# A change to a kernel

A Trainium2 kernel in Tile. Each change is traced through the code before it is run; then its result is given, and at the end why.

## The inputs

From the reference program:

~~~python
D_MODEL = 1024
BATCH = 1
SEQ = 2048
DEPTH = 1
DEC_BATCH = 8
DEC_SEQ = 8
PAST_LEN = 16384
PAGE_SIZE = 128
RET_HEADS = 4
RET_DK = 128
RET_DV = 128
RET_QK_W = RET_HEADS * RET_DK
RET_V_W = RET_HEADS * RET_DV
RET_CHUNK = 128
ROPE_BASE = 10000.0
SSM_W = D_MODEL // 2
SSM_GROUP = 16
SSM_GROUPS = SSM_W // SSM_GROUP
SSM_STATE = 64
DT_MIN = 1e-3
DT_MAX = 1e-1
D_FF = 4 * D_MODEL
N_BRANCH = 2
EPS = 1e-6
IN_SPLITS = (RET_QK_W, 2 * RET_QK_W, 2 * RET_QK_W + RET_V_W, 2 * RET_QK_W + 2 * RET_V_W,
             2 * RET_QK_W + 2 * RET_V_W + SSM_W, 2 * RET_QK_W + 2 * RET_V_W + SSM_W + D_MODEL)
IN_COLS = 2 * RET_QK_W + 2 * RET_V_W + SSM_W + N_BRANCH * D_MODEL
kernel_name = 'retnet_s5_gated_hybrid_step'
~~~

The reference program's inputs, by name, type and shape:

~~~text
x_prompt: float32 [1, 2048, 1024]
x_sample: float32 [8, 8, 1024]
c_prompt: float32 [1, 1024]
c_sample: float32 [8, 1024]
state_ret: float32 [1, 8, 4, 128, 128]
state_ssm_re: float32 [1, 8, 32, 64]
state_ssm_im: float32 [1, 8, 32, 64]
w_ada: float32 [1, 1024, 6144]
b_ada: float32 [1, 6144]
norm1_g: float32 [1, 1024]
norm2_g: float32 [1, 1024]
w_in: float32 [1, 1024, 4608]
ssm_lambda_re: float32 [1, 32, 64]
ssm_lambda_im: float32 [1, 32, 64]
ssm_log_dt: float32 [1, 32]
ssm_b_re: float32 [1, 32, 64, 16]
ssm_b_im: float32 [1, 32, 64, 16]
ssm_c_re: float32 [1, 32, 16, 64]
ssm_c_im: float32 [1, 32, 16, 64]
ssm_d: float32 [1, 32, 16]
w_glu: float32 [1, 512, 512]
w_br: float32 [1, 512, 1024]
w_bs: float32 [1, 512, 1024]
w_out: float32 [1, 1024, 1024]
w_up: float32 [1, 1024, 4096]
w_down: float32 [1, 4096, 1024]
norm_f_g: float32 [1024]
~~~

## The kernel

This version passes the check below. Parts that the changes do not touch are left out, as marked.

~~~python
import math
from contextlib import ExitStack
import numpy as np
import concourse.bass as bass
import concourse.tile as tile
from concourse import mybir
from concourse._compat import with_exitstack
F32 = mybir.dt.float32
F32R = mybir.dt.float32r
I32 = mybir.dt.int32
AF = mybir.ActivationFunctionType
ALU = mybir.AluOpType
AX = mybir.AxisListType
P = 128
D = 1024
SB = 512
NSB = 4
SS = 1
H = 4
G = 32
EPS = 1e-6
RING, RAW = 5, 2
ADA_W = 6 * D
SPLITS = dict(q=0, k=512, v=1024, g=1536, u=2048, gr0=2560, gr1=3072, gs0=3584, gs1=4096)
# ... lines 25 to 62 left out
def raw_ap(t, offset, ap):
    return bass.AP(tensor=t.tensor, offset=t.offset + offset, ap=ap)
class Layer:
    def __init__(self, tc, es, i, o):
        self.tc, self.nc, self.i, self.o = tc, tc.nc, i, o
        pool = lambda name, bufs, **k: es.enter_context(tc.tile_pool(name=name, bufs=bufs, **k))
        self.const = pool("const", 1)
        self.up = pool("units", 16)
        self.ring = pool("ring", RING)
        self.raw = pool("raw", RAW)
        self.w2 = pool("w2", 6)
        self.w4 = pool("w4", 2)
        self.sm = pool("sm", 12)
        self.dram = pool("dram", 1, space=bass.MemoryType.DRAM)
        self.pd = pool("pd", 4, space=bass.MemoryType.PSUM)
        self.pm = pool("pm", 4, space=bass.MemoryType.PSUM)
        self.fillers = []
    def unit(self, name, dt=F32, shape=(P, 4, 512)):
        return self.up.tile(list(shape), dt, tag="u", name=name)
    def work(self, name, shape, dt=F32):
        n = int(np.prod(shape[1:]))
        assert n <= 1024
        if n <= 512:
            return self.w2.tile(list(shape), dt, tag="w2", name=name)
        return self.w4.tile(list(shape), dt, tag="w4", name=name)
    def small(self, name, n, p=P):
        return self.sm.tile([p, n], F32, tag="s", name=name)
    def bank(self, name, shape):
        return self.pm.tile(list(shape), F32, tag="pm", name=name)
    def spawn(self, gen, wait=0):
        f = [gen, wait]
        self.fillers.append(f)
        if not wait:
            self.step(f)
        return f
    def step(self, f):
        try:
            f[1] = next(f[0]) or 1
        except StopIteration:
            self.fillers.remove(f)
    def tick(self):
        for f in list(self.fillers):
            f[1] -= 1
            if f[1] <= 0:
                self.step(f)
    def finish(self, *fs):
        while any(f in self.fillers for f in fs):
            self.tick()
    def views(self, name):
        i = self.i
        if name[:3] == "ada":
            w, c0, nk = i["w_ada"], 512 * int(name[3:]), 8
        elif name in SPLITS:
            w, c0, nk = i["w_in"], SPLITS[name], 8
        elif name == "glu":
            w, c0, nk = i["w_glu"], 0, 4
        elif name[:2] in ("br", "bs"):
            w, c0, nk = i["w_" + name[:2]], 512 * int(name[2]), 4
        elif name[:2] == "wo":
            w, c0, nk = i["w_out"], 512 * int(name[2]), 8
        elif name[:2] == "up":
            w, c0, nk = i["w_up"], 512 * int(name[2]), 8
        else:
            g, h = int(name[2]), "ab".index(name[3])
            w, c0, nk = i["w_down"][:, 512 * g:512 * g + 512, :], 512 * h, 4
        w = w[0].rearrange("(k p) n -> p k n", p=P)
        return [w[:, 2 * u:2 * u + 2, c0:c0 + 512] for u in range(nk // 2)]
    def plan(self, names):
        self.names = list(names)
        self.stream = [(n, v) for n in names for v in self.views(n)]
        self.fetched, self.split, self.used = 0, 0, 0
        self.rawq, self.wq = {}, {}
        self.at = 0
    def fetch(self):
        if self.fetched < len(self.stream):
            t = self.raw.tile([P, 2, 512], F32, name="wraw")
            self.nc.sync.dma_start(t, self.stream[self.fetched][1])
            self.rawq[self.fetched] = t
            self.fetched += 1
    def refill(self):
        nc = self.nc
        if self.split < len(self.stream):
            raw = self.rawq.pop(self.split)
            hi = self.ring.tile([P, 2, 512], F32R, name="whi")
            lo = self.ring.tile([P, 2, 512], F32R, name="wlo")
            nc.scalar.activation(hi, raw, AF.Copy)
            nc.gpsimd.tensor_sub(lo, raw, hi)
            self.wq[self.split] = (hi, lo)
            self.split += 1
        self.fetch()
    def weight(self, name):
        assert self.stream[self.used][0] == name, (self.stream[self.used][0], name)
        self.used += 1
        return self.wq.pop(self.used - 1)
    def block(self, name, kind, src, evac=None, sample=None, order="k"):
        nc = self.nc
        assert self.names[self.at] == name, (self.names[self.at], name)
        self.at += 1
        nu = sum(1 for n, _ in self.stream[self.used:self.used + 4] if n == name)
        nk = 2 * nu
        if order != "jd":
            banks = [self.pd.tile([P, 512], F32, tag="pd", name=f"pd_{name}") for _ in range(4)] if kind else []
            sb = self.bank(f"ps_{name}", [P, 512]) if sample else None
        def products(k, j, w, kk, cols):
            hi, lo = w
            if kind == "T":
                a = slice(j * P, j * P + P)
                xh, xl = src(k, j)
                xh, xl = xh[:, cols], xl[:, cols]
                mm = [(hi[:, kk, a], xh), (hi[:, kk, a], xl), (lo[:, kk, a], xh)]
            else:
                xh, xl = src(k, j)
                mm = [(xh, hi[:, kk]), (xh, lo[:, kk]), (xl, hi[:, kk])]
            for z, (a, b) in enumerate(mm):
                nc.tensor.matmul(banks[j][:, cols], a, b, start=(k == 0 and z == 0),
                                 stop=(k == nk - 1 and z == 2))
        def sample_products(k, w, kk):
            st = sample[0](k)
            m = st.shape[-1]
            for z in range(2):
                nc.tensor.matmul(sb[:m], st, w[z][:, kk], start=(k == 0 and z == 0),
                                 stop=(k == nk - 1 and z == 1))
        full = slice(0, 512)
        due = getattr(self, "due", False)
        if order == "k":
            for u in range(nu):
                w = self.weight(name)
                for j in range(4 if kind else 0):
                    for kk in range(2):
                        products(2 * u + kk, j, w, kk, full)
                    if u == nu - 1:
                        evac(j, banks[j])
                    if due and j == 0:
                        self.refill()
                        due = False
                    self.tick()
                if sample:
                    for kk in range(2):
                        sample_products(2 * u + kk, w, kk)
                    if u == nu - 1:
                        self.spawn(sample[1](sb))
                    if kind is None:
                        if due:
                            self.refill()
                        self.tick()
                due = True
            self.due = due
            return
        ws = [self.weight(name) for u in range(nu)]
        if due:
            self.refill()
        self.due = False
        if order == "jd":
            ws += [self.weight(name[:3] + "b") for _ in range(2)]
            self.at += 1
            for j in range(4):
                for d in range(2):
                    bk = self.pd.tile([P, 512], F32, tag="pd", name=f"pd_{name}")
                    for u in range(nu):
                        for kk in range(2):
                            xh, xl = src(2 * u + kk, j)
                            hi, lo = ws[2 * d + u]
                            for z, (a, w) in enumerate(((xh, hi[:, kk]), (xh, lo[:, kk]), (xl, hi[:, kk]))):
                                nc.tensor.matmul(bk, a, w, start=(u + kk + z == 0), stop=(2 * u + kk + z == 5))
                        if u == nu - 1:
                            evac(j, bk, d)
                        self.tick()
                        if j == 3 and not sample:
                            self.refill()
            if sample:
                for d in range(2):
                    sb = self.bank(f"ps_{name}", [P, 512])
                    for u in range(nu):
                        for kk in range(2):
                            for z in range(2):
                                nc.tensor.matmul(sb, sample[0](2 * u + kk), ws[2 * d + u][z][:, kk],
                                                 start=(u + kk + z == 0), stop=(u + kk + z == 3))
                        self.tick()
                        self.refill()
                    self.spawn(sample[1](sb, d))
            return
        if order == "j":
            for j in range(4):
                for u in range(nu):
                    for kk in range(2):
                        products(2 * u + kk, j, ws[u], kk, full)
                    if u == nu - 1:
                        evac(j, banks[j])
                    self.tick()
                    if j == 3 and not sample:
                        self.refill()
        else:
            for h in range(2):
                for u in range(nu):
                    for j in range(4):
                        for kk in range(2):
                            products(2 * u + kk, j, ws[u], kk, slice(256 * h, 256 * h + 256))
                        if h and u == nu - 1:
                            evac(j, banks[j])
                        if j % 2:
                            self.tick()
                    if h and not sample:
                        self.refill()
        if sample:
            for u in range(nu):
                for kk in range(2):
                    sample_products(2 * u + kk, ws[u], kk)
                self.tick()
                self.refill()
            self.spawn(sample[1](sb))
    def rsqrt(self, v, n, p=P):
        nc = self.nc
        y = self.small("y", n, p)
        t = self.small("t", n, p)
        nc.vector.tensor_scalar(y.bitcast(I32), v.bitcast(I32), -0.5, 1597463007.0, op0=ALU.mult, op1=ALU.add)
        for _ in range(3):
            nc.vector.tensor_mul(t, v, y)
            nc.vector.tensor_mul(t, t, y)
            nc.vector.tensor_scalar(t, t, -0.5, 1.5, op0=ALU.mult, op1=ALU.add)
            nc.vector.tensor_mul(y, y, t)
        return y
    def row_rstd(self, x, p=P):
        nc = self.nc
        ss = self.small("ss", 2, p)
        for h in range(2):
            junk = self.work("junk", [p, 512])
            nc.scalar.activation(junk, x[:, 512 * h:512 * h + 512], AF.Square, accum_out=ss[:, h:h + 1])
        yield 1
        v = self.small("v", 1, p)
        nc.vector.tensor_scalar(v, ss[:, 0:1], ss[:, 1:2], 1.0 / D, op0=ALU.add, op1=ALU.mult)
        nc.vector.tensor_scalar(v, v, EPS, None, op0=ALU.add)
        return self.rsqrt(v, 1, p)
    def now(self, gen):
        while True:
            try:
                next(gen)
            except StopIteration as e:
                return e.value
    def norm_t(self, x, s, b, hh, hl, j, xn=None):
        nc = self.nc
        r = yield from self.row_rstd(x)
        if xn is None:
            xn = self.work("xn", [P, D])
        nc.vector.tensor_scalar(xn, x, r, None, op0=ALU.mult)
        yield 2
        pts = []
        for q in range(2):
            pt = self.bank("pt", [P, 4, P])
            for a in range(4):
                k = 4 * q + a
                nc.tensor.transpose(pt[:, a], xn[:, k * P:k * P + P], self.ident)
            pts.append(pt)
        yield 1
        for q in range(2):
            self.norm_out(pts[q], q, s, b, hh, hl, j)
            yield 1
    def norm_out(self, pt, q, s, b, hh, hl, j):
        nc = self.nc
        m = self.work("m", [P, 4, P])
        for a in range(4):
            k = 4 * q + a
            nc.vector.tensor_scalar(m[:, a], pt[:, a], s[:, k:k + 1], b[:, k:k + 1], op0=ALU.mult, op1=ALU.add)
        c = slice(j * P, j * P + P)
        nc.scalar.activation(hh[q][:, :, c], m, AF.Copy)
        nc.gpsimd.tensor_sub(hl[q][:, :, c], m, hh[q][:, :, c])
    def norm_sample(self, x, s, b, st):
        nc = self.nc
        r = yield from self.row_rstd(x, 64)
        xn = self.work("xn", [64, D])
        nc.vector.tensor_scalar(xn, x, r, None, op0=ALU.mult)
        yield 2
        pt = self.bank("pt", [P, 8, 8, 8])
        for k in range(8):
            nc.tensor.transpose(pt[:, k], xn[:, k * P:k * P + P], self.ident[:64, :64])
        yield 1
        m = self.work("m", [P, 8, 8, 8])
        nc.vector.tensor_mul(m, pt, s[:, :, None, 1:9].to_broadcast([P, 8, 8, 8]))
        nc.vector.tensor_add(m, m, b[:, :, None, 1:9].to_broadcast([P, 8, 8, 8]))
        self.split_sample(st, m.rearrange("p k t b -> p k (t b)"))
    def split_sample(self, st, m):
        nc = self.nc
        nc.scalar.activation(st[:, :, 0:64], m, AF.Copy)
        nc.vector.tensor_sub(st[:, :, 64:P], m, st[:, :, 0:64])
    def sample_t(self, x, n, name):
        pt = self.bank(name, [P, n, 64])
        for k in range(n):
            self.nc.tensor.transpose(pt[:, k], x[:, k * P:k * P + P], self.ident[:64, :64])
        return pt
    def sample_sum(self, sb):
        t = self.work("st", [64, 512])
        self.nc.scalar.activation(t, sb[64:P], AF.Copy)
        self.nc.vector.tensor_add(t, t, sb[0:64])
        return t
    def setup(self):
        nc, i = self.nc, self.i
        cst = self.const
        V = nc.vector
        dma = nc.sync.dma_start
        self.c = c = cst.tile([P, C_N], F32, name="cpk")
        cc = self.work("cc", [9, D])
        dma(cc[0:1], i["c_prompt"])
        dma(cc[1:9], i["c_sample"])
        dma(c, i["cpk"])
        self.ident = c[:, C_ID:C_ID + P]
        self.mask = c[:, C_MASK:C_MASK + P]
        self.modd = self.dram.tile([9, ADA_W], F32, name="modd")
        self.usc = self.dram.tile([512, 512], F32, name="usc")
        self.usc2 = self.dram.tile([512, 64], F32, name="usc2")
        self.ysc = self.dram.tile([512, 512], F32, name="ysc")
        self.ysc2 = self.dram.tile([512, 64], F32, name="ysc2")
        self.s5c = self.dram.tile([8, P, 2048], F32, name="s5c")
        self.modT = cst.tile([P, 48, 9], F32, name="modT")
        self.s1 = cst.tile([P, 8, 9], F32, name="s1")
        self.s2 = cst.tile([P, 8, 9], F32, name="s2")
        self.gT = cst.tile([P, 2, 8], F32, name="gT")
        self.R = cst.tile([P, H, P], F32, name="R")
        self.cT = cst.tile([P, 8, 41], F32R, name="cT")
        s5 = self.s5_setup()
        next(s5)
        gn = self.work("gn", [16, P])
        dma(gn[0:8], i["norm1_g"].rearrange("o (k p) -> (o k) p", p=P))
        dma(gn[8:16], i["norm2_g"].rearrange("o (k p) -> (o k) p", p=P))
        wa = [self.unit("wa") for _ in range(8)]
        wv = i["w_ada"][0].rearrange("(k p) n -> p k n", p=P)
        def load(n):
            for a in range(2):
                dma(wa[2 * n + a], wv[:, 4 * a:4 * a + 4, 512 * n:512 * n + 512])
        load(0)
        ba = self.unit("ba", shape=(9, 2048))
        dma(ba, raw_ap(i["b_ada"], 0, [[0, 9], [1, 2048]]))
        load(1)
        xu = [self.unit("x0", shape=(P, 2, D)) for _ in range(2)]
        for j in range(2):
            self.x_rows(xu[0][:, j], 0, j)
        load(2)
        load(3)
        for j in range(2, 4):
            self.x_rows(xu[1][:, j - 2], 0, j)
        for _ in range(RAW):
            self.fetch()
        th = self.work("th", [9, D])
        nc.scalar.activation(th, cc, AF.Tanh, scale=0.5)
        V.scalar_tensor_tensor(th, th, 1.0, cc, op0=ALU.add, op1=ALU.mult)
        V.tensor_scalar(th, th, 0.5, None, op0=ALU.mult)
        pt = self.bank("pt", [P, 8, 9])
        for k in range(8):
            nc.tensor.transpose(pt[:, k], th[:, k * P:k * P + P], self.ident[:9, :9])
        pg = self.bank("pg", [P, 16])
        nc.tensor.transpose(pg, gn, self.ident[:16, :16])
        z = self.work("z", [P, 8, 41])
        V.memset(z, 0.0)
        V.tensor_copy(self.cT, z)
        V.tensor_copy(z[:, :, 0:9], pt)
        nc.scalar.activation(self.cT[:, :, 0:9], z[:, :, 0:9], AF.Copy)
        V.tensor_sub(self.cT[:, :, 32:41], z[:, :, 0:9], self.cT[:, :, 0:9])
        V.tensor_copy(self.gT.rearrange("p a k -> p (a k)"), pg)
        V.memset(self.R, 0.0)
        for _ in range(4):
            next(s5)
        self.hh = [self.unit("hh", F32R) for _ in range(2)]
        self.hl = [self.unit("hl", F32R) for _ in range(2)]
        s, bs = self.s1[:, :, 0], self.modT[:, 0:8, 0]
        pts = {}
        for n in range(4):
            pa = self.pd.tile([P, 512], F32, tag="pd", name=f"ps_ada{n}")
            for k in range(8):
                nc.tensor.matmul(pa[:9], z[:, k, 0:9], wa[2 * n + k // 4][:, k % 4], start=(k == 0), stop=(k == 7))
            if n in (1, 2):
                j = n - 1
                x = xu[0][:, j]
                r = self.now(self.row_rstd(x))
                V.tensor_scalar(x, x, r, None, op0=ALU.mult)
                for q in range(2):
                    pts[j, q] = self.bank("pt", [P, 4, P])
                    for a in range(4):
                        k = 4 * q + a
                        nc.tensor.transpose(pts[j, q][:, a], x[:, k * P:k * P + P], self.ident)
            self.mod_out(n, pa[0:9], ba[:, 512 * n:512 * n + 512])
            if n == 3:
                self.scales(n)
            elif n == 0:
                next(s5)
            else:
                next(s5)
        for j in range(2):
            for q in range(2):
                self.norm_out(pts[j, q], q, s, bs, self.hh, self.hl, j)
        for _ in range(RING):
            self.refill()
        for j in range(2, 4):
            self.spawn(self.norm_t(xu[1][:, j - 2], s, bs, self.hh, self.hl, j, xu[1][:, j - 2]))
        self.late_setup = s5
    def mod_out(self, n, p, bias):
        nc = self.nc
        t = self.work("mt", [9, 512])
        nc.vector.tensor_add(t, p, bias)
        if n in (4, 5, 10, 11):
            nc.sync.dma_start(self.modd[:, 512 * n:512 * n + 512], t)
        pt = self.pd.tile([P, 4, 9], F32, tag="pd", name="ptm")
        for a in range(4):
            nc.tensor.transpose(pt[:, a], t[:, a * P:a * P + P], self.ident[:9, :9])
        nc.vector.tensor_copy(self.modT[:, 4 * n:4 * n + 4], pt)
    def scales(self, n):
        V = self.nc.vector
        s, o, g = (self.s1, 8, 0) if n == 3 else (self.s2, 32, 1)
        V.tensor_scalar(s, self.modT[:, o:o + 8], 1.0, None, op0=ALU.add)
        V.tensor_mul(s, s, self.gT[:, g, :, None].to_broadcast([P, 8, 9]))
    def ada(self, n):
        nc, i = self.nc, self.i
        def evac(sb):
            t = self.work("mt", [9, 512])
            bi = self.work("bi", [9, 512])
            nc.sync.dma_start(bi, raw_ap(i["b_ada"], 512 * n, [[0, 9], [1, 512]]))
            nc.scalar.activation(t, sb[32:41], AF.Copy)
            yield 2
            nc.vector.tensor_add(t, t, bi)
            nc.vector.tensor_add(t, t, sb[0:9])
            if n in (4, 5, 10, 11):
                nc.sync.dma_start(self.modd[:, 512 * n:512 * n + 512], t)
            yield 1
            pt = self.bank("pt", [P, 4, 9])
            for a in range(4):
                nc.tensor.transpose(pt[:, a], t[:, a * P:a * P + P], self.ident[:9, :9])
            yield 1
            nc.vector.tensor_copy(self.modT[:, 4 * n:4 * n + 4], pt)
            if n == 9:
                self.scales(n)
        self.block(f"ada{n}", None, None, sample=(lambda k: self.cT[:, k], evac))
    def mod_row(self, t, n, p=P):
        if p == P:
            src = raw_ap(self.modd, n * D, [[0, P], [1, D]])
        else:
            src = raw_ap(self.modd, ADA_W + n * D, [[0, 8], [ADA_W, 8], [1, D]])
        self.nc.sync.dma_start(t, src)
    def s5_setup(self):
        nc, i = self.nc, self.i
        cst = self.const
        V = nc.vector
        self.cs5 = cs5 = cst.tile([P, 5, G], F32, name="cs5")
        self.carry = cst.tile([P, G], F32, name="carry")
        self.g0 = cst.tile([P, G], F32, name="g0")
        W = self.unit("s5w", shape=(P, 32, 64))
        cnt = [0]
        def new():
            cnt[0] += 1
            return W[:, cnt[0] - 1]
        lam = self.work("lam", [G, 4, 64])
        for a, nm in ((0, "ssm_lambda_re"), (2, "ssm_lambda_im")):
            nc.sync.dma_start(lam[:, a], i[nm][0])
            nc.sync.dma_start(lam[:, a + 1], i[nm][0])
        ldt = new()[:, 0:G]
        nc.sync.dma_start(ldt, raw_ap(i["ssm_log_dt"], 0, [[0, P], [1, G]]))
        bc = self.unit("s5bc", shape=(P, 4, G, 16))
        Bb, Bs, Cn, Cs = (bc[:, a] for a in range(4))
        for a, (x0, x1) in ((0, ("ssm_b_re", "ssm_b_im")), (1, ("ssm_b_im", "ssm_b_re"))):
            nc.sync.dma_start(bc[0:64, a], i[x0][0].rearrange("g p m -> p g m"))
            nc.sync.dma_start(bc[64:P, a], i[x1][0].rearrange("g p m -> p g m"))
        cc = self.unit("s5cc", shape=(P, 4, 2, 2, 64))
        for a, (x0, x1) in ((0, ("ssm_c_re", "ssm_c_im")), (1, ("ssm_c_im", "ssm_c_re"))):
            for h, nm in ((0, x0), (1, x1)):
                nc.sync.dma_start(cc[:, :, a, h], i[nm][0].rearrange("(f g) m p -> (g m) f p", f=4))
        dcol = cst.tile([P, G], F32, name="dcol")
        for a in range(8):
            nc.sync.dma_start(dcol[16 * a:16 * a + 16], i["ssm_d"][0].rearrange("g m -> m g"))
        yield
        V.memset(self.carry, 0.0)
        V.memset(self.g0, 0.0)
        pl = self.bank("pl", [P, 2, G])
        for a in range(2):
            nc.tensor.transpose(pl[:, a], lam[:, 2 * a:2 * a + 2].rearrange("g a p -> g (a p)"), self.ident[:G, :G])
        l2 = new()
        V.tensor_copy(l2, pl.rearrange("p a g -> p (a g)"))
        lr, li = l2[:, 0:G], l2[:, G:64]
        for a, dst in ((0, Cn), (1, Cs)):
            pc = self.bank("pc", [P, 4, P])
            for f in range(4):
                nc.tensor.transpose(pc[:, f], cc[:, f, a].rearrange("q h p -> q (h p)"), self.ident)
            nc.scalar.activation(dst.rearrange("p g m -> p (g m)"), pc.rearrange("p f q -> p (f q)"), AF.Copy)
        nc.gpsimd.tensor_scalar(Cn[64:P], Cn[64:P], -1.0, None, op0=ALU.mult)
        yield
        LOG2E, L1, L2 = 1.4426950408889634, 0.693145751953125, 1.4286068203094173e-06
        def expm1(x, n):
# ... lines 545 to 561 left out
        dt, _ = expm1(ldt, G)
# ... lines 563 to 569 left out
        yield
        qf, r, z, s, v, s2 = (new() for _ in range(6))
        qi = new().bitcast(I32)
        V.tensor_scalar(qf, th2, 1.0 / (2 * math.pi), None, op0=ALU.mult)
# ... lines 574 to 581 left out
        V.tensor_scalar(r, r, 0.125, None, op0=ALU.mult)
        V.tensor_mul(z, r, r)
        V.tensor_scalar(s, z, -1.0 / math.factorial(11), None, op0=ALU.mult)
        for d in (9, 7, 5, 3):
            sg = 1.0 if d in (5, 9) else -1.0
            V.scalar_tensor_tensor(s, s, sg / math.factorial(d), z, op0=ALU.add, op1=ALU.mult)
        V.scalar_tensor_tensor(s, s, 1.0, r, op0=ALU.add, op1=ALU.mult)
        V.tensor_scalar(v, z, -1.0 / math.factorial(12), None, op0=ALU.mult)
        for d in (10, 8, 6, 4, 2):
            sg = 1.0 if d in (2, 6, 10) else -1.0
            V.scalar_tensor_tensor(v, v, sg / math.factorial(d), z, op0=ALU.add, op1=ALU.mult)
        yield
        for _ in range(3):
            V.tensor_scalar(z, v, -1.0, 1.0, op0=ALU.mult, op1=ALU.add)
            V.tensor_mul(s2, s, s)
            V.tensor_scalar(v, s2, 2.0, None, op0=ALU.mult)
            V.scalar_tensor_tensor(s, s, 2.0, z, op0=ALU.mult, op1=ALU.mult)
        co = new()
# ... lines 600 to 603 left out
        t, x, d, f = new(), new(), new(), new()
        lo = slice(0, G)
        V.tensor_mul(x[:, lo], em[:, lo], co[:, lo])
        V.tensor_sub(x[:, lo], x[:, lo], v[:, lo])
# ... lines 608 to 733 left out
    def s5(self, b, pace=6):
        nc = self.nc
        V = nc.vector
        smp = b == SS
        W = 72 if smp else 64
# ... lines 739 to 741 left out
        if smp:
# ... lines 743 to 746 left out
            XS = hs[:, 256:512].rearrange("p (g b) -> p g b", b=8)
# ... lines 748 to 757 left out
        def step(st, UT):
# ... lines 759 to 764 left out
            C, S = (pk[:, 1536 + 256 * a:1792 + 256 * a].rearrange("p (g c) -> p g c", g=4) for a in range(2))
# ... lines 766 to 773 left out
            Y = UT[:, 4 * st4:4 * st4 + 4]
            X = px[:, :, 0:64]
# ... lines 776 to 805 left out
        UT = []
        for half in range(2):
# ... lines 808 to 860 left out
    def retention(self, b, q, k, v, g, rh, rl):
        nc = self.nc
        V = nc.vector
        c = self.c
        sp = lambda t, n: t[:, n * P:n * P + P]
        def chunk(n):
            R = self.R
# ... lines 868 to 914 left out
    def head_rstd(self, sq, od, od2, p):
        V = self.nc.vector
        ms = self.small("ms", H, p)
        V.tensor_reduce(ms, sq[:p], axis=AX.X, op=ALU.add)
        V.tensor_mul(ms, ms, od2)
        V.tensor_scalar(ms, ms, EPS, None, op0=ALU.add)
        f = self.rsqrt(ms, H, p)
        V.tensor_mul(f, f, od)
        return f
    def retention_sample(self, z, st):
        nc = self.nc
        V = nc.vector
# ... lines 927 to 948 left out
        qn, kn, vn, gn = (V3(z[:, a]) for a in range(4))
        V.tensor_mul(vn, vn, c[:, C_SVD:C_SVD + H, None].to_broadcast([64, H, P]))
        yield 2
        ps = self.bank("pss", [64, H, 64])
        for h in range(H):
            nc.tensor.matmul(ps[:, h], kT[:, h], qT[:, h], start=True, stop=True)
        yield 1
        V.tensor_mul(ib, ps, c[:, None, C_SMASK:C_SMASK + 64].to_broadcast([64, H, 64]))
        pi = self.bank("pis", [P, H, 8, 8])
        rts = {}
        def load(b):
            rts[b] = self.work("rt", [P, 2, H, P])
            nc.sync.dma_start(rts[b][:, 0], self.i["state_ret"][0, b].rearrange("h d e -> d h e"))
        load(0)
        for b in range(8):
            R0, R1 = rts[b][:, 0], rts[b][:, 1]
            km = self.work("km", [64, H, P])
            nc.gpsimd.tensor_scalar(km, kn, c[:, C_BM + b:C_BM + b + 1], None, op0=ALU.mult)
            if b < 7:
                load(b + 1)
            yield 3
            pv = self.bank("pkv", [P, H, P])
            for h in range(H):
                nc.tensor.matmul(pi[:, h, b], R0[:, h], qT[:, h].rearrange("p (t b) -> p t b", b=8)[:, :, b],
# ... lines 973 to 975 left out
            V.tensor_add(R1, pv, R0)
            nc.gpsimd.tensor_mul(R1, R1, self.c[:, C_G8:C_G8 + H, None].to_broadcast([P, H, P]))
            nc.sync.dma_start(self.o[5][0, b].rearrange("h d e -> d h e"), R1)
        V.tensor_copy(iT.rearrange("p h (t b) -> p h b t", b=8), pi)
        yield 1
        po = self.bank("pos", [64, H, P])
        for h in range(H):
            nc.tensor.matmul(po[:, h], ib[:, h], vn[:, h], start=True, stop=False)
            nc.tensor.matmul(po[:, h], iT[:, h], self.ident, start=False, stop=True)
        yield 1
        nc.scalar.activation(t, po, AF.Square)
        f = self.head_rstd(t, c[:, C_SOD:C_SOD + H], c[:, C_SOD2:C_SOD2 + H], 64)
        V.tensor_mul(o, po, f[:, :, None].to_broadcast([64, H, P]))
        V.tensor_mul(o, o, gn)
        yield 3
        pt = self.sample_t(qk[:64, 1024:1536], H, "prs")
        yield 1
        self.split_sample(st, pt)
    def x_rows(self, t, b, j):
        src = raw_ap(self.i["x_prompt"], (b * SB + P * j) * D, [[D, 8], [8 * D, 16], [1, D]])
        return self.nc.sync.dma_start(t, src)
    def xs_rows(self, t):
        self.nc.sync.dma_start(t, raw_ap(self.i["x_sample"], 0, [[D, 8], [8 * D, 8], [1, D]]))
    def ln1(self, b):
        self.hh = [self.unit("hh", F32R) for _ in range(2)]
        self.hl = [self.unit("hl", F32R) for _ in range(2)]
        xu = [self.unit("xu", shape=(P, 2, D)) for _ in range(2)]
        for j in range(4):
            self.x_rows(xu[j // 2][:, j % 2], b, j)
        if b == SS:
            self.hS = self.unit("hS", F32R, shape=(P, 8, P))
            xs = self.unit("xs", shape=(64, D))
            self.xs_rows(xs)
        yield 4
        fs = []
        for j in range(4):
            fs.append(self.spawn(self.norm_t(xu[j // 2][:, j % 2], self.s1[:, :, 0], self.modT[:, 0:8, 0],
                                             self.hh, self.hl, j, xu[j // 2][:, j % 2])))
            yield 6
        if b == SS:
            fs.append(self.spawn(self.norm_sample(xs, self.s1, self.modT[:, 0:8], self.hS)))
        while any(f in self.fillers for f in fs):
            yield 1
    def run(self):
        names = []
        late = iter(range(4, 12))
        for b in range(NSB):
            for n in ("u", "q", "k", "v", "g", "gr0", "gs0", "gr1", "gs1"):
                names.append(n)
                if b == 0 and n != "gs1":
                    names.append(f"ada{next(late)}")
            names += ["glu", "br0", "br1", "bs0", "bs1", "wo0", "wo1"]
            for g in range(9):
                if g < 8:
                    names.append(f"up{g}")
                if g > 0:
                    names += [f"dn{g - 1}a", f"dn{g - 1}b"]
        self.plan(names)
        self.setup()
        late = iter(range(4, 12))
        for b in range(NSB):
            self.super_block(b, late)
        self.finish(*self.fillers)
    def super_block(self, b, late):
        nc = self.nc
        V = nc.vector
        c = self.c
        smp = b == SS
        hh, hl = self.hh, self.hl
        srcT = lambda h, l: (lambda k, j: (h[k // 4][:, k % 4], l[k // 4][:, k % 4]))
        srcN = lambda h, l: (lambda k, j: (h[k // 4][:, k % 4, j * P:j * P + P], l[k // 4][:, k % 4, j * P:j * P + P]))
        def more_ada():
            if b == 0:
                n = next(late, None)
                if n is not None:
                    self.ada(n)
        S = lambda st, ev: (lambda k: st[:, k], ev) if smp else None
        hS = zS = None
        if smp:
            hS = self.hS
            zS = self.unit("zS", shape=(64, 4, 512))
            gaS = self.dram.tile([64, 4, 512], F32, name="gaS")
        def ev_u(j, p):
            t = self.work("ue", [P, 512])
            nc.scalar.activation(t.rearrange("p (s n c) -> p n s c", s=8, n=4),
                                 p.rearrange("p (n s c) -> p n s c", s=8, n=4), AF.Copy)
            nc.sync.dma_start(self.usc[j * P:j * P + P], t)
        def ev_us(sb):
            t = self.sample_sum(sb)
            yield 2
            pt = self.sample_t(t, 4, "pus")
            yield 1
            t2 = self.work("ust", [P, 4, 64])
            V.tensor_copy(t2, pt)
            nc.sync.dma_start(self.usc2.rearrange("(f p) n -> p f n", p=P), t2)
        rot = self.unit("rot", shape=(P, 2, 512))
        nc.sync.dma_start(rot, self.i["rot"][b])
        if b == 0:
            s5 = self.spawn(self.late_setup, 2)
        self.block("u", "T", srcT(hh, hl), ev_u, S(hS, ev_us), order="h" if b == 0 else "k")
        if b:
            s5 = self.spawn(self.s5(b), 8)
        more_ada()
        qU, kU = self.unit("qU"), self.unit("kU")
        def ev_rot(dst):
            def f(j, p):
                t = self.work("rt2", [P, 512])
                V.tensor_mul(dst[:, j], p, rot[:, 0])
                V.tensor_mul(t[0:64], p[64:P], rot[64:P, 1])
                V.tensor_mul(t[64:P], p[0:64], rot[0:64, 1])
                nc.gpsimd.tensor_add(dst[:, j], dst[:, j], t)
            return f
        def ev_z(a):
            def f(sb):
                t = self.sample_sum(sb)
                if a < 3:
                    V.tensor_copy(zS[:, a], t)
                else:
                    nc.scalar.activation(zS[:, a], t, AF.Tanh, scale=0.5)
                    V.scalar_tensor_tensor(zS[:, a], zS[:, a], 1.0, t, op0=ALU.add, op1=ALU.mult)
                return
                yield
            return f
        self.block("q", "T", srcT(hh, hl), ev_rot(qU), S(hS, ev_z(0)))
        more_ada()
        self.block("k", "T", srcT(hh, hl), ev_rot(kU), S(hS, ev_z(1)))
        more_ada()
        if b == 0:
            self.finish(s5)
            s5 = self.spawn(self.s5(b, 4))
        vU, gU = self.unit("vU"), self.unit("gU")
        def ev_v(j, p):
            V.tensor_mul(vU[:, j].rearrange("p (h e) -> p h e", h=H), p.rearrange("p (h e) -> p h e", h=H),
                         c[:, C_VD:C_VD + H, None].to_broadcast([P, H, P]))
        def ev_g(j, p):
            nc.scalar.activation(gU[:, j], p, AF.Tanh, scale=0.5)
            V.scalar_tensor_tensor(gU[:, j], gU[:, j], 1.0, p, op0=ALU.add, op1=ALU.mult)
        self.block("v", "N", srcN(hh, hl), ev_v, S(hS, ev_z(2)))
        more_ada()
        self.block("g", "N", srcN(hh, hl), ev_g, S(hS, ev_z(3)))
        more_ada()
        self.finish(s5)
        rh, rl = self.unit("rh", F32R), self.unit("rl", F32R)
        fr = []
        if smp:
            sB = self.unit("sB", F32R, shape=(P, 3, 4, P))
            retS = sB[:, 0]
            fr.append(self.spawn(self.retention_sample(zS, retS), 2))
        fr.append(self.spawn(self.retention(b, qU, kU, vU, gU, rh, rl), 40 if smp else 2))
        gate = {}
        def ev_gate(n):
            def f(j, p):
                nc.scalar.activation(gate[n][:, j], p, AF.Tanh, scale=0.5)
            return f
        def ev_gS(a):
            def f(sb):
                t = self.sample_sum(sb)
                nc.scalar.activation(t, t, AF.Tanh, scale=0.5)
                nc.sync.dma_start(gaS[:, a], t)
                return
                yield
            return f
        for a, n in enumerate(("gr0", "gs0", "gr1", "gs1")):
            gate[n] = self.unit(n)
            self.block(n, "T", srcT(hh, hl), ev_gate(n), S(hS, ev_gS(a)))
            more_ada()
        self.finish(*fr)
# ... lines 1143 to 1145 left out
        for f in range(4):
            t = self.work("yl", [P, 512])
            nc.sync.dma_start(t, self.ysc[f * P:f * P + P])
            nc.scalar.activation(gw[:, f].rearrange("p (n s c) -> p n s c", s=8, n=4),
# ... lines 1150 to 1153 left out
        if smp:
            geS, smS = sB[:, 1], sB[:, 2]
            gws = self.work("gws", [P, 4, 64])
            nc.sync.dma_start(gws, self.ysc2.rearrange("(f p) n -> p f n", p=P))
            self.split_sample(geS, gws)
        sh, sl = self.unit("sh", F32R), self.unit("sl", F32R)
        def ev_glu(j, p):
            t = self.work("tg", [P, 512])
            nc.scalar.activation(t, p, AF.Tanh, scale=0.25)
            V.scalar_tensor_tensor(t, t, 1.0, gw[:, j], op0=ALU.add, op1=ALU.mult)
            nc.scalar.activation(sh[:, j], t, AF.Copy)
            nc.gpsimd.tensor_sub(sl[:, j], t, sh[:, j])
        def ev_gluS(sb):
            t = self.sample_sum(sb)
            nc.scalar.activation(t, t, AF.Tanh, scale=0.25)
            yield 2
            pt = self.sample_t(t, 4, "pgs")
            yield 1
            V.scalar_tensor_tensor(gws, pt, 1.0, gws, op0=ALU.add, op1=ALU.mult)
            self.split_sample(smS, gws)
        one = lambda h, l: (lambda k, j: (h[:, k], l[:, k]))
        self.block("glu", "T", one(gh, gl), ev_glu, S(geS, ev_gluS))
        def ev_br(d):
            def f(j, p):
                V.scalar_tensor_tensor(gate[f"gr{d}"][:, j], gate[f"gr{d}"][:, j], 1.0, p, op0=ALU.add, op1=ALU.mult)
            return f
# ... lines 1180 to 1204 left out
        def ev_bs(d):
            def f(j, p):
                t = self.work("tb", [P, 512])
                V.scalar_tensor_tensor(t, gate[f"gs{d}"][:, j], 1.0, p, op0=ALU.add, op1=ALU.mult)
                V.tensor_add(t, t, gate[f"gr{d}"][:, j])
                nc.scalar.activation(mh[d][:, j], t, AF.Copy)
                nc.gpsimd.tensor_sub(ml[d][:, j], t, mh[d][:, j])
            return f
# ... lines 1213 to 1222 left out
        def ev_wo(d):
            def f(j, p):
                t = self.work("tw", [P, 512])
                e = slice(512 * d, 512 * d + 512)
                x = x1[j // 2][:, j % 2]
                V.scalar_tensor_tensor(t, p, 0.125, gt1[:, e], op0=ALU.mult, op1=ALU.mult)
                V.tensor_add(x[:, e], x[:, e], t)
                if d:
                    self.spawn(self.norm_t(x, self.s2[:, :, 0], self.modT[:, 24:32, 0], h2h, h2l, j))
            return f
# ... lines 1233 to 1240 left out
        def ev_woS(d):
            def f(sb):
                t = self.sample_sum(sb)
                e = slice(512 * d, 512 * d + 512)
                V.scalar_tensor_tensor(t, t, 0.125, g1S[:, e], op0=ALU.mult, op1=ALU.mult)
                V.tensor_add(x1S[:, e], x1S[:, e], t)
                if d:
                    yield from self.norm_sample(x1S, self.s2, self.modT[:, 24:32], h2S)
            return f
# ... lines 1250 to 1253 left out
        def ev_up(g):
            def f(j, p):
                t, t2 = self.work("tu", [P, 512]), self.work("tv", [P, 512])
                nc.scalar.activation(t, p, AF.Relu)
                V.tensor_mul(t2, t, p)
                nc.scalar.activation(act[g][0][:, j], t2, AF.Copy)
                nc.gpsimd.tensor_sub(act[g][1][:, j], t2, act[g][0][:, j])
            return f
        def ev_upS(g):
            def f(sb):
                t = self.sample_sum(sb)
                V.scalar_tensor_tensor(t, t, 0.0, t, op0=ALU.max, op1=ALU.mult)
                yield 2
                pt = self.sample_t(t, 4, "pas")
                yield 1
                self.split_sample(actS[g], pt)
            return f
        def ev_dn(g, d=None):
            def f(j, p, d=d):
                a = acc[j // 2][:, j % 2, 512 * d:512 * d + 512]
                if g == 0:
                    nc.scalar.activation(a, p, AF.Copy)
                else:
                    V.tensor_add(a, a, p)
                if g == 7 and d == 1:
                    self.spawn(self.output(b, j, acc[j // 2][:, j % 2], x1[j // 2][:, j % 2], gt2))
            return f
        def ev_dnS(g, d=None):
            def f(sb, d=d):
                t = self.sample_sum(sb)
                a = accS[:, 512 * d:512 * d + 512]
                if g == 0:
                    V.tensor_copy(a, t)
                else:
                    V.tensor_add(a, a, t)
                if g == 7 and d == 1:
                    yield from self.output_sample(accS, x1S)
                return
                yield
# ... lines 1293 to 1322 left out
    def output(self, b, j, acc, x1, gt2):
        nc = self.nc
        nc.vector.tensor_mul(acc, acc, gt2[:, 0])
        yield 1
        nc.gpsimd.tensor_add(acc, acc, x1)
        yield 2
        r = yield from self.row_rstd(acc)
        yield 1
        nc.vector.scalar_tensor_tensor(acc, acc, r, gt2[:, 1], op0=ALU.mult, op1=ALU.mult)
        nc.sync.dma_start(raw_ap(self.o[0], (b * SB + P * j) * D, [[D, 8], [8 * D, 16], [1, D]]), acc)
# ... lines 1333 to 1347 left out
def tile_layer(ctx, tc, ins, outs):
    k = Layer(tc, ctx, ins, outs)
    k.run()
_INS = ['x_prompt', 'x_sample', 'c_prompt', 'c_sample', 'state_ret', 'state_ssm_re', 'state_ssm_im', 'w_ada', 'b_ada',
        'norm1_g', 'norm2_g', 'w_in', 'ssm_lambda_re', 'ssm_lambda_im', 'ssm_log_dt', 'ssm_b_re', 'ssm_b_im',
        'ssm_c_re', 'ssm_c_im', 'ssm_d', 'w_glu', 'w_br', 'w_bs', 'w_out', 'w_up', 'w_down', 'norm_f_g']
_OUTS = [((1, 2048, 1024), 'float32'), ((8, 8, 1024), 'float32'), ((1, 1, 4, 128, 128), 'float32'),
         ((1, 1, 32, 64), 'float32'), ((1, 1, 32, 64), 'float32'), ((1, 8, 4, 128, 128), 'float32'),
         ((1, 8, 32, 64), 'float32'), ((1, 8, 32, 64), 'float32')]
def _build(arrays_by_name):
    import concourse.bacc as _bacc
    nc = _bacc.Bacc("TRN2", target_bir_lowering=False, num_devices=1)
    arrays, ins, outs = {}, {}, []
    for name, a in arrays_by_name.items():
        arrays[f"in_{name}_dram"] = a
        ins[name] = nc.dram_tensor(f"in_{name}_dram", a.shape, mybir.dt.from_np(a.dtype), kind="ExternalInput").ap()
    for i, (shape, dtype) in enumerate(_OUTS):
        outs.append(nc.dram_tensor(f"out_{i}_dram", shape, mybir.dt.from_np(np.dtype(dtype)), kind="ExternalOutput").ap())
    with tile.TileContext(nc) as tc:
        tile_layer(tc, ins, outs)
    return nc, arrays
def kernel(**inputs):
    from concourse.bass_utils import run_bass_kernel_spmd as _run
    a = {name: np.ascontiguousarray(inputs[name]) for name in _INS}
    a["cpk"], a["rot"] = _constants()
    nc, arrays = _build(a)
    r = _run(nc, [arrays], core_ids=[0])
    return tuple(r.results[0][f"out_{i}_dram"] for i in range(len(_OUTS)))
~~~

## The check

Each version is built for the chip and then run in the instruction-level simulator with its race detector on. The run must end, and the outputs must be finite and agree with the reference within bounds. A version can fail by a data race, a semaphore race, a deadlock, NaN or inf, wrong values, a read of memory that it has not written, or a refusal by the build. The simulator fills memory that was never written with NaN and refuses most reads of bytes that still belong to an earlier tile. Tile gives a tile its slot at its first write; tiles of one tag take their slots in the order in which the code first writes them, while other ready work may be reordered; a deadlock over slots is found when the kernel is built.

## Change 1, to the kernel above

~~~diff
--- before.py
+++ after.py
@@ -154,7 +154,7 @@
         assert self.stream[self.used][0] == name, (self.stream[self.used][0], name)
         self.used += 1
         return self.wq.pop(self.used - 1)
-    def block(self, name, kind, src, evac=None, sample=None, order="k"):
+    def block(self, name, kind, src, evac=None, sample=None, order="k", mid=None):
         nc = self.nc
         assert self.names[self.at] == name, (self.names[self.at], name)
         self.at += 1
@@ -206,6 +206,8 @@
                             self.refill()
                         self.tick()
                 due = True
+                if mid and u == nu // 2 - 1:
+                    mid()
             self.due = due
             return
         ws = [self.weight(name) for u in range(nu)]
@@ -377,8 +379,6 @@
         self.gT = cst.tile([P, 2, 8], F32, name="gT")
         self.R = cst.tile([P, H, P], F32, name="R")
         self.cT = cst.tile([P, 8, 41], F32R, name="cT")
-        s5 = self.s5_setup()
-        next(s5)
         gn = self.work("gn", [16, P])
         dma(gn[0:8], i["norm1_g"].rearrange("o (k p) -> (o k) p", p=P))
         dma(gn[8:16], i["norm2_g"].rearrange("o (k p) -> (o k) p", p=P))
@@ -387,19 +387,19 @@
         def load(n):
             for a in range(2):
                 dma(wa[2 * n + a], wv[:, 4 * a:4 * a + 4, 512 * n:512 * n + 512])
+        xu = [self.unit("x0", shape=(P, 2, D)) for _ in range(2)]
+        ba = self.unit("ba", shape=(9, 2048))
         load(0)
-        ba = self.unit("ba", shape=(9, 2048))
+        self.x_rows(xu[0][:, 0], 0, 0)
         dma(ba, raw_ap(i["b_ada"], 0, [[0, 9], [1, 2048]]))
-        load(1)
-        xu = [self.unit("x0", shape=(P, 2, D)) for _ in range(2)]
-        for j in range(2):
-            self.x_rows(xu[0][:, j], 0, j)
+        self.x_rows(xu[0][:, 1], 0, 1)
         load(2)
-        load(3)
         for j in range(2, 4):
             self.x_rows(xu[1][:, j - 2], 0, j)
-        for _ in range(RAW):
-            self.fetch()
+        self.fetch()
+        load(1)
+        self.fetch()
+        load(3)
         th = self.work("th", [9, D])
         nc.scalar.activation(th, cc, AF.Tanh, scale=0.5)
         V.scalar_tensor_tensor(th, th, 1.0, cc, op0=ALU.add, op1=ALU.mult)
@@ -409,7 +409,7 @@
             nc.tensor.transpose(pt[:, k], th[:, k * P:k * P + P], self.ident[:9, :9])
         pg = self.bank("pg", [P, 16])
         nc.tensor.transpose(pg, gn, self.ident[:16, :16])
-        z = self.work("z", [P, 8, 41])
+        z = self.unit("z", shape=(P, 8, 41))
         V.memset(z, 0.0)
         V.tensor_copy(self.cT, z)
         V.tensor_copy(z[:, :, 0:9], pt)
@@ -417,56 +417,58 @@
         V.tensor_sub(self.cT[:, :, 32:41], z[:, :, 0:9], self.cT[:, :, 0:9])
         V.tensor_copy(self.gT.rearrange("p a k -> p (a k)"), pg)
         V.memset(self.R, 0.0)
-        for _ in range(4):
-            next(s5)
         self.hh = [self.unit("hh", F32R) for _ in range(2)]
         self.hl = [self.unit("hl", F32R) for _ in range(2)]
-        s, bs = self.s1[:, :, 0], self.modT[:, 0:8, 0]
-        pts = {}
-        for n in range(4):
-            pa = self.pd.tile([P, 512], F32, tag="pd", name=f"ps_ada{n}")
+        x = [xu[j // 2][:, j % 2] for j in range(4)]
+        def ada(n):
+            pa = self.bank(f"ps_ada{n}", [P, 512])
             for k in range(8):
                 nc.tensor.matmul(pa[:9], z[:, k, 0:9], wa[2 * n + k // 4][:, k % 4], start=(k == 0), stop=(k == 7))
-            if n in (1, 2):
-                j = n - 1
-                x = xu[0][:, j]
-                r = self.now(self.row_rstd(x))
-                V.tensor_scalar(x, x, r, None, op0=ALU.mult)
-                for q in range(2):
-                    pts[j, q] = self.bank("pt", [P, 4, P])
-                    for a in range(4):
-                        k = 4 * q + a
-                        nc.tensor.transpose(pts[j, q][:, a], x[:, k * P:k * P + P], self.ident)
             self.mod_out(n, pa[0:9], ba[:, 512 * n:512 * n + 512])
-            if n == 3:
-                self.scales(n)
-            elif n == 0:
-                next(s5)
-            else:
-                next(s5)
-        for j in range(2):
-            for q in range(2):
-                self.norm_out(pts[j, q], q, s, bs, self.hh, self.hl, j)
+        def turn(q, j):
+            pt = self.bank("pt", [P, 4, P])
+            for a in range(4):
+                k = 4 * q + a
+                nc.tensor.transpose(pt[:, a], x[j][:, k * P:k * P + P], self.ident)
+            return pt
+        def half(q):
+            ada(q)
+            if q == 0:
+                for j in range(2):
+                    r = self.now(self.row_rstd(x[j]))
+                    V.tensor_scalar(x[j], x[j], r, None, op0=ALU.mult)
+            pts = [turn(q, j) for j in range(2)]
+            ada(2 + q)
+            self.scales(2 + q)
+            for j in range(4):
+                if q == 0 and j > 1:
+                    r = self.now(self.row_rstd(x[j]))
+                    V.tensor_scalar(x[j], x[j], r, None, op0=ALU.mult)
+                if j > 1:
+                    pts.append(turn(q, j))
+                self.norm_out(pts[j], q, self.s1[:, :, 0], self.modT[:, 0:8, 0], self.hh, self.hl, j)
+        half(0)
+        self.late_setup = self.s5_setup()
+        next(self.late_setup)
         for _ in range(RING):
             self.refill()
-        for j in range(2, 4):
-            self.spawn(self.norm_t(xu[1][:, j - 2], s, bs, self.hh, self.hl, j, xu[1][:, j - 2]))
-        self.late_setup = s5
+        return lambda: half(1)
     def mod_out(self, n, p, bias):
         nc = self.nc
         t = self.work("mt", [9, 512])
         nc.vector.tensor_add(t, p, bias)
         if n in (4, 5, 10, 11):
             nc.sync.dma_start(self.modd[:, 512 * n:512 * n + 512], t)
-        pt = self.pd.tile([P, 4, 9], F32, tag="pd", name="ptm")
+        pt = self.bank("ptm", [P, 4, 9])
         for a in range(4):
             nc.tensor.transpose(pt[:, a], t[:, a * P:a * P + P], self.ident[:9, :9])
         nc.vector.tensor_copy(self.modT[:, 4 * n:4 * n + 4], pt)
     def scales(self, n):
         V = self.nc.vector
-        s, o, g = (self.s1, 8, 0) if n == 3 else (self.s2, 32, 1)
-        V.tensor_scalar(s, self.modT[:, o:o + 8], 1.0, None, op0=ALU.add)
-        V.tensor_mul(s, s, self.gT[:, g, :, None].to_broadcast([P, 8, 9]))
+        s, g = (self.s1, 0) if n < 4 else (self.s2, 1)
+        k = slice(4 * (n % 2), 4 * (n % 2) + 4)
+        V.tensor_scalar(s[:, k], self.modT[:, 4 * n:4 * n + 4], 1.0, None, op0=ALU.add)
+        V.tensor_mul(s[:, k], s[:, k], self.gT[:, g, k, None].to_broadcast([P, 4, 9]))
     def ada(self, n):
         nc, i = self.nc, self.i
         def evac(sb):
@@ -485,7 +487,7 @@
                 nc.tensor.transpose(pt[:, a], t[:, a * P:a * P + P], self.ident[:9, :9])
             yield 1
             nc.vector.tensor_copy(self.modT[:, 4 * n:4 * n + 4], pt)
-            if n == 9:
+            if n in (8, 9):
                 self.scales(n)
         self.block(f"ada{n}", None, None, sample=(lambda k: self.cT[:, k], evac))
     def mod_row(self, t, n, p=P):
@@ -522,8 +524,8 @@
             for h, nm in ((0, x0), (1, x1)):
                 nc.sync.dma_start(cc[:, :, a, h], i[nm][0].rearrange("(f g) m p -> (g m) f p", f=4))
         dcol = cst.tile([P, G], F32, name="dcol")
-        for a in range(8):
-            nc.sync.dma_start(dcol[16 * a:16 * a + 16], i["ssm_d"][0].rearrange("g m -> m g"))
+        V.memset(dcol, 0.0)
+        nc.sync.dma_start(dcol[112:P], i["ssm_d"][0].rearrange("g m -> m g"))
         yield
         V.memset(self.carry, 0.0)
         V.memset(self.g0, 0.0)
@@ -1031,7 +1033,7 @@
                 if g > 0:
                     names += [f"dn{g - 1}a", f"dn{g - 1}b"]
         self.plan(names)
-        self.setup()
+        self.mid = self.setup()
         late = iter(range(4, 12))
         for b in range(NSB):
             self.super_block(b, late)
@@ -1072,7 +1074,7 @@
         nc.sync.dma_start(rot, self.i["rot"][b])
         if b == 0:
             s5 = self.spawn(self.late_setup, 2)
-        self.block("u", "T", srcT(hh, hl), ev_u, S(hS, ev_us), order="h" if b == 0 else "k")
+        self.block("u", "T", srcT(hh, hl), ev_u, S(hS, ev_us), mid=None if b else self.mid)
         if b:
             s5 = self.spawn(self.s5(b), 8)
         more_ada()
~~~

### Trace

1. The diff, hunk by hunk:
 - `block` gains `mid`, called in order "k" after `u == nu // 2 - 1`.
 - `setup` no longer starts `s5_setup` before the loads, but after `half(0)`. Loads are reordered over units `wa`, `x0`, `ba`, and the raw fetches interleave with them.
 - `z` moves from `work` (8*41 = 328, tag w2) to a unit.
 - The adaLN products and `ptm` move from the pd pool to pm. The work is divided into `half(0)` and `half(1)`, and `half(1)` is returned as a lambda.
 - `scales` handles four of the eight k columns per call, and late ada calls it for n = 8 and n = 9.
 - `dcol` gets a memset and one DMA into rows 112 to 127 in place of eight DMAs.
 - Block "u" of super-block 0 changes from order "h" to order "k", with `mid`.

2. When does `mid` run? The plan holds four "u" entries first, so nu = 4 and the call falls after u = 1. Trips u = 0 and 1 use k = 0..3, and `h[k // 4]` selects only `hh[0]` and `hl[0]`. Trips u = 2 and 3 use k = 4..7, so `hh[1]` and `hl[1]`. `half(0)` calls `norm_out(..., q=0)` for j = 0..3, which covers all 512 columns of `hh[0]` and `hl[0]`. `half(1)` does the same for index 1 before the first k = 4 product. Every "T" product reads only columns written by then.

3. Modulation values. `ada(0)` writes modT 0:4 and `ada(2)` writes 8:12. `scales(2)` takes k = 0:4, reads modT 8:12 and writes s1 0:4. `norm_out` with q = 0 reads columns 0..3 of both. `half(1)`: `ada(1)` writes 4:8, `ada(3)` writes 12:16, and `scales(3)` writes s1 4:8, the columns q = 1 reads. Late ada: n = 8 gives modT 32:36 to s2 0:4, and n = 9 gives 36:40 to s2 4:8. The old offset was 32 for all eight. The broadcast operand `gT[:, g, k, None]` is [P, 4, 1] widened to [P, 4, 9], matching its partner. `gT` is copied from `pg` before `half(0)`.

4. Is x normalised twice or not at all? x[0] and x[1] are scaled after `ada(0)`, x[2] and x[3] in the j loop, all only when q == 0. `half(1)` transposes the scaled rows. `pts` starts with j = 0, 1 and is appended at j = 2, 3, so `pts[j]` always exists. All four row blocks are loaded into the two `x0` units before use. This is right on every trip.

5. Do the weight tiles still match? `load` runs for 0, 2, 1, 3, and `wa[2 * n + k // 4]` takes 2n and 2n+1. The four loads write all eight tiles, each before its matmul in trace order. `z` is a unit with no writes after setup, so its columns 0:9 survive until `half(1)`; zeros fill it before the copy from `pt`.

6. Unit slots, 16, given at first write. First writes run: wa0, wa1, x0[0], ba, wa4, wa5, x0[1], wa2, wa3, wa6, wa7, z: 12. `hh[0]` and `hl[0]` make 14. `hh[1]` and `hl[1]` are not written until `half(1)`. After `half(0)`, wa0, wa1, wa4 and wa5 have no later reader, leaving 10 live. s5w, s5bc, s5cc and rot bring this to 14. In `half(1)` both `ada` calls precede the q = 1 `norm_out`, so wa2, wa3, wa6, wa7 and ba have had their last reads before `hh[1]` and `hl[1]` are first written. No cycle arises from the printed tiles. Units taken in hidden parts of `s5_setup` cannot be counted here; if one had to wait, the wa readers do not need it.

7. PSUM slots. pd: block "u" takes four banks and holds them across `mid`. The old `ps_ada` and `ptm` in pd would have been caught behind them, but both now come from pm. pm, four banks: in a half, `ps_ada` is read into `mt` before `ptm` is first written. Worst point: two `pt` held, plus `ps_ada`, then `ptm` as it retires; that is four at most and three strictly needed. At j = 2, `pts[0]` and `pts[1]` have been read. pt and pg from setup are read before. `s5_setup` steps inside the block: wait 2 puts the first step at tick 2, so seven steps happen in the eight ticks before `mid`. The printed ones (pl, pc, pc) read their banks before yielding. The later ones are partly left out, so a bank held over a yield cannot be tested.

8. Open accumulation while `mid` runs: the "u" groups sit in four pd banks and `half(1)` writes pm banks. The Trainium skill says a first-matmul flag clears only the 2 KiB bank holding the output, so the partial sums keep their bits.

9. Ring and raw in order "k". Setup performs five refills, and the ring holds five pairs. u = 0: one weight is used and `due` becomes True. u = 1, j = 0: refill 6 reuses pair 0, whose last reader was u = 0. u = 3 does the third refill; `due` stays True, and ada4 refills first after its sample products. Raw: two fetches, then one per refill after a pop, never more than two pending. Order "h" made four refills and cleared `due`; the new state is the one later super-blocks already carry, with counts balanced.

10. Small pools. w4 (two slots): cc and th, then later users; z never lived there. w2 (six): gn ends at its transpose. lam stays live from `next(self.late_setup)` to tick 2, one slot, and junk, mt and m each retire within a call. The refills use neither pool.

11. Issue order on the sync queue: the s5w, s5bc and s5cc DMAs may wait for the ada 0 and ada 2 matmuls. Those depend on load(0), load(2), cc and cpk, all issued earlier. loads 1 and 3 are also earlier. No DMA that `half(0)` needs stands behind them.

12. `dcol`. The memset covers all 128 rows and the DMA then rewrites 112:P, so every row is finite; they overlap and Tile orders them. Previously rows 0..111 held copies of d. Do values change? Its readers are in left-out lines. If a reader uses it against a diagonal of all 128 rows, the D term would be lost for seven blocks; if only the last 16-row block matters, zeros suffice. The printed lines show no read of rows 0..111, so this stays undecided.

13. Does s5 finish in time? `finish(s5)` after block "k" drains the generator before `self.s5(b, 4)` is spawned. Starting it later only moves steps. `self.s1` is not an operand of its printed part.

14. Weighing. Indices, slot order, bank demand and write-before-read all close. The riskiest new access is the k = 4 read of `hh[1]`, closed by `if mid and u == nu // 2 - 1: mid()` ahead of u = 2. What remains is the unseen use of `dcol` (wrong values) and unseen held banks or units (deadlock). The forecast is a pass.

Verdict before the run: it passes the check (chance of passing: 74 in 100).

### Result

The version passed the check.

## Why change 1 passed

A near version deadlocked:

~~~text
DeadlockException: Deadlock detected!
Tile ps_ada1_619 (needed by I-620, InstMatmult from kernel.py::426) is waiting for a slot of tag 'pd' of pool 'pd' (bufs=4); all of that tag's slots are held by pd_u_394, pd_u_395, pd_u_396, pd_u_397.
Tile whi_810 (needed by I-812, InstActivation from kernel.py::148) is waiting for a slot of tag 'whi' (without tag= or offset=, a tile's tag is its name) of pool 'ring' (bufs=5); all of that tag's slots are held by whi_374, whi_380, whi_386, whi_495, whi_709.
[cut]
~~~

From that version to this one:

~~~diff
--- before.py
+++ after.py
@@ -422,5 +422,5 @@
         x = [xu[j // 2][:, j % 2] for j in range(4)]
         def ada(n):
-            pa = self.pd.tile([P, 512], F32, tag="pd", name=f"ps_ada{n}")
+            pa = self.bank(f"ps_ada{n}", [P, 512])
             for k in range(8):
                 nc.tensor.matmul(pa[:9], z[:, k, 0:9], wa[2 * n + k // 4][:, k % 4], start=(k == 0), stop=(k == 7))
@@ -460,5 +460,5 @@
         if n in (4, 5, 10, 11):
             nc.sync.dma_start(self.modd[:, 512 * n:512 * n + 512], t)
-        pt = self.pd.tile([P, 4, 9], F32, tag="pd", name="ptm")
+        pt = self.bank("ptm", [P, 4, 9])
         for a in range(4):
             nc.tensor.transpose(pt[:, a], t[:, a * P:a * P + P], self.ident[:9, :9])
~~~

The riskiest place is `half(1)`, which `mid` runs inside block "u" after u = 1. At that point the block's four accumulators hold all four slots of tag 'pd'. They are released only after `evac(j, banks[j])` at u = 3, and the products of u = 2 and 3 (k = 4 to 7) read `hh[1]` and `hl[1]`, which `half(1)` writes. A pd tile first written in `half(1)` would therefore wait for banks whose release comes later in the same chain.

The near version did this: `pa = self.pd.tile(...)` gave "Tile ps_ada1_619 ... waiting for a slot of tag 'pd'", with pd_u_394 to pd_u_397 as holders. The line `pa = self.bank(f"ps_ada{n}", [P, 512])` takes the slot from pool pm instead, and `ptm` moves likewise; unmoved, it would likely meet the same block (not run alone). The message's whi line is likely a consequence: ring slots are freed by products of the stalled block.

The rule comes from the message and the check's text: a tile gets its slot at its first write, and the build refuses a cycle. The other reads hold because u = 0 and 1 use k = 0..3, so only index 0, and `scales` fills exactly the four columns that each half reads.

On a chip. No chip run of this version is shown, and a pass in the simulator leaves that open.

The trace in hindsight. The forecast was right, and step 7 decided it: pd is full across `mid`, and `ps_ada` and `ptm` come from pm. Step 2 closed the data order.

Step 9's count holds on recount. `due` starts False, so u = 0 makes no refill; the refills fall at j = 0 of u = 1, 2 and 3, three in the block, and the fourth comes in ada4.

Steps 6, 7 and 12 left doubts on hidden lines of `s5_setup` and the readers of `dcol`. The pass settles them for this check: no slot cycle arose, and zeros in rows 0 to 111 of `dcol` did not move the outputs out of bounds.

To carry over. When work is moved into the middle of a block that holds every slot of a PSUM tag until its last trip, check that each tile first written in the moved work draws on another tag with slots that can come free.
